# A change to a kernel

A Trainium2 kernel in raw Bass. Each change is traced through the code before it is run; then its result is given, and at the end why.

## The inputs

From the reference program:

~~~python
D_MODEL = 1024
BATCH = 1
SEQ = 512
DEPTH = 2
GRID_W = 64
CTX_LEN = 256
N_MIXERS = 2
D_FF = 4 * D_MODEL
NORM_EPS = 1e-6
ROPE_THETA = 10000.0
DN_HEAD_DIM = 128
DN_HEADS = D_MODEL // DN_HEAD_DIM
DN_WIDTH = DN_HEADS * DN_HEAD_DIM
DN_PROJ = 4 * DN_WIDTH + 4 * DN_HEADS
DN_CONV_W = 5
DN_CHUNK = 64
DA_HEAD_DIM = 64
DA_HEADS = D_MODEL // (2 * DA_HEAD_DIM)
DA_V_DIM = 2 * DA_HEAD_DIM
DA_QK_WIDTH = DA_HEADS * 2 * DA_HEAD_DIM
DA_V_WIDTH = DA_HEADS * DA_V_DIM
DA_PROJ = 2 * DA_QK_WIDTH + DA_V_WIDTH
Q_BLOCK = 128
N_DN_LAYERS = (DEPTH + 1) // 2
N_DA_LAYERS = DEPTH // 2
kernel_name = 'hybrid_deltanet_diffattn_dit_block'
_drawn_inputs = setup_inputs
def setup_inputs(seed: int = 0) -> dict:
    key = jax.random.key(seed)
    ks = jax.random.split(key, 20)
    f32 = jnp.float32
    def normal(k, shape, scale):
        return jax.random.normal(k, shape, f32) * scale
    dt = jnp.exp(jax.random.uniform(ks[12], (N_DN_LAYERS, 2, DN_HEADS), f32,
                                    math.log(1e-3), math.log(1e-1)))
    return {
        'x': normal(ks[0], (BATCH, SEQ, D_MODEL), 1.0),
        'c': normal(ks[1], (BATCH, D_MODEL), 1.0),
        'ctx': normal(ks[2], (BATCH, CTX_LEN, D_MODEL), 1.0),
        'c_ctx': normal(ks[3], (D_MODEL,), 1.0),
        'ada_w': normal(ks[4], (DEPTH, D_MODEL, 6 * D_MODEL), 0.5 * D_MODEL ** -0.5),
        'ada_b': normal(ks[5], (DEPTH, 6 * D_MODEL), 0.02),
        'norm_w': 1.0 + normal(ks[6], (DEPTH, 2, D_MODEL), 0.02),
        'mlp_w1': normal(ks[7], (DEPTH, D_MODEL, D_FF), D_MODEL ** -0.5),
        'mlp_w2': normal(ks[8], (DEPTH, D_FF, D_MODEL), D_FF ** -0.5),
        'dn_w_in': normal(ks[9], (N_DN_LAYERS, D_MODEL, DN_PROJ), D_MODEL ** -0.5),
        'dn_conv': normal(ks[10], (N_DN_LAYERS, DN_CONV_W, 3 * DN_WIDTH), DN_CONV_W ** -0.5),
        'dn_a_log': jnp.log(jax.random.uniform(ks[11], (N_DN_LAYERS, 2, DN_HEADS), f32, 1.0, 16.0)),
        'dn_dt_bias': dt + jnp.log(-jnp.expm1(-dt)),
        'dn_out_norm': 1.0 + normal(ks[13], (N_DN_LAYERS, DN_HEAD_DIM), 0.02),
        'dn_w_out': normal(ks[14], (N_DN_LAYERS, DN_WIDTH, D_MODEL), DN_WIDTH ** -0.5),
        'da_w_qkv': normal(ks[15], (N_DA_LAYERS, D_MODEL, DA_PROJ), D_MODEL ** -0.5),
        'da_lambda': normal(ks[16], (N_DA_LAYERS, 4, DA_HEAD_DIM), 0.1),
        'da_subln': 1.0 + normal(ks[17], (N_DA_LAYERS, DA_V_DIM), 0.02),
        'da_w_out': normal(ks[18], (N_DA_LAYERS, DA_V_WIDTH, D_MODEL), DA_V_WIDTH ** -0.5),
        'final_norm': 1.0 + normal(ks[19], (D_MODEL,), 0.02),
    }
def setup_inputs(seed=0):
    import zlib
    import numpy as np
    out = dict(_drawn_inputs(seed))
    spreads = {}
    factors = {'norm_w': 3.962,
     'dn_out_norm': 8.0,
     'da_lambda': 4.396,
     'da_subln': 8.0,
     'final_norm': 2.842}
    for name, (base, spread) in spreads.items():
        noise = np.random.default_rng([zlib.crc32(name.encode()), seed]).standard_normal(out[name].shape)
        drawn = base * np.exp(spread * noise) if base else spread * noise
        out[name] = jnp.asarray(drawn.astype(out[name].dtype))
    for name, factor in factors.items():
        out[name] = (out[name] * factor).astype(out[name].dtype)
    return out
~~~

## The kernel

This version passes the check below. Parts that the changes do not touch are left out, as marked.

~~~python
from contextlib import ExitStack
import numpy as np
import concourse.bass as bass
from concourse import mybir
F32 = mybir.dt.float32
F32R = mybir.dt.float32r
ACT = mybir.ActivationFunctionType
ALU = mybir.AluOpType
AX_X = mybir.AxisListType.X
P = 128
D = 1024
KC = D // P
CTX, LAT = 256, 512
TOK = CTX + LAT
NT = TOK // P
HEADS = 8
SLOT = TOK + 4
# ... lines 18 to 20 left out
NM = 2 * NT
LATS, CTXS = slice(CTX, TOK), slice(0, CTX)
GROUPS = ((LATS, LAT, 0), (CTXS, CTX, 1))
S_DNIN, S_DNOUT, S_MLP0, S_QKV, S_DAOUT, S_MLP1, S_END = 0, 32, 40, 104, 128, 136, 200
ORDER = (tuple(range(NT)), (1, 0, 5, 4, 3, 2))
def off(c):
    return P * c + (4 if c >= 2 else 0)
def constants():
# ... lines 29 to 32 left out
        for level in range(LEVELS):
# ... lines 34 to 40 left out
    row, col = (n // 64).astype(np.float32), (n % 64).astype(np.float32)
# ... lines 42 to 45 left out
def build(nc, A):
    ctx = ExitStack()
    with ctx:
        top = [16512]
        nc_off = {}
        def at(name, shape, dt=F32, where=None):
            size = int(np.prod(shape[1:])) * 4
            if where is None:
                where = top[0]
                top[0] += (size + 31) // 32 * 32
            nc_off[name] = where
            t = nc.alloc_sbuf_tensor_at(name, shape, dt, offset=where)
            return t
        def sem(name):
            return ctx.enter_context(nc.semaphore(name))
        cst = at("cst", [P, 6, P])
        ident, ones = cst[:, 0, :], cst[:, 1, :]
# ... lines 63 to 68 stand in the diff
        vecT = at("vecT", [P, 3, P])
        mods = at("mods", [P, 2, 48, 2])
        wmod = at("wmod", [P, 4, KC, 2])
# ... lines 72 to 75 left out
        sc32 = at("sc32", [P, 4, 16])
        cT = at("cT", [P, KC, 2])
        eps, one = at("eps", [P, 1]), at("one", [P, 1])
# ... lines 79 to 85 left out
        top[0] = region_s + 12416
        adaw = [at(f"adaw{i}", [P, KC, P]) for i in range(2)]
        region_q = top[0]
        qkv = at("qkv", [P, 24, SLOT])
# ... lines 90 to 93 left out
        xin = at("xin", [P, NT, D], where=region_q)
        sqb = at("sqb", [P, KC, TOK], where=region_q + 24576)
        vecR = at("vecR", [P, 3, P], where=region_q + 49152)
        wgr = at("wgr", [P, KC, 32], where=region_q + 64000)
        wgh = at("wgh", [P, KC, 32], F32R, where=region_q + 65024)
# ... lines 99 to 122 stand in the diff
        mtmp = at("mtmp", [P, 2, TOK], where=region_q + 49152)
        msq = at("msq", [P, 2, TOK], where=region_q + 55296)
        qT = at("qT", [P, HEADS, LAT], where=region_q)
        kT = at("kT", [P, HEADS, TOK], where=region_q + 16384)
        vT = at("vT", [P, HEADS, TOK], where=region_q + 40960)
# ... lines 128 to 142 left out
        bank = ctx.enter_context(nc.psum_tensor("bank", [P, 8, 512], F32))
        pb = [bank[:, i, :] for i in range(8)]
# ... lines 145 to 149 left out
        hi_done, lo_done, proj_done, drained = sem("hi_done"), sem("lo_done"), sem("proj_done"), sem("drained")
# ... lines 151 to 153 left out
        mod_ready = sem("mod_ready")
# ... lines 155 to 158 left out
        sc_all, xT_lat, xT_ctx = sem("sc_all"), sem("xT_lat"), sem("xT_ctx")
        o_sum = [sem(f"o_sum{d}") for d in range(2)]
        ga, gv, gp = sem("ga"), sem("gv"), sem("gp")
        xr_ready, conv_step, silu_done, z_ready, zs = sem("xr_ready"), sem("conv_step"), sem("silu_done"), sem("z_ready"), [sem(f"z_stored{i}") for i in range(2)]
        x_res = sem("x_res")
        relu_done, sq_done, hid_hi, hid_lo = sem("relu_done"), sem("sq_done"), sem("hid_hi"), sem("hid_lo")
        s_lvl, s_zin = sem("s_lvl"), sem("s_zin")
        l2_sq, l2_ss, l2_sd, l2_rc, qk_ready = sem("l2_sq"), sem("l2_ss"), sem("l2_sd"), sem("l2_rc"), sem("qk_ready")
        sc_ready, gu_ready, grow_ps, eg_ready = sem("sc_ready"), sem("gu_ready"), sem("grow_ps"), sem("eg_ready")
# ... lines 168 to 173 stand in the diff
        r_ready = [sem(f"r_ready{d}") for d in range(2)]
        nu_ps = [sem(f"nu_ps{d}") for d in range(2)]
        nu_ready = [sem(f"nu_ready{d}") for d in range(2)]
        o_ps = [sem(f"o_ps{d}") for d in range(2)]
        ds_ps = [sem(f"ds_ps{d}") for d in range(2)]
        s_new = [sem(f"s_new{d}") for d in range(2)]
        head_out = sem("head_out")
# ... lines 181 to 192 left out
        def row(t, i):
            return t[:, ds(i), :].rearrange("p a n -> p (a n)")
        def bc(ap, n):
            return ap.unsqueeze(2).broadcast_to([P, ap.shape[1], n])
        def over(ap, n):
            return ap.unsqueeze(1).broadcast_to([P, n, ap.shape[1]])
        def chunks(t, c0, n):
# ... lines 200 to 210 stand in the diff
        def gate(layer, part, o, v):
            return mods[:, layer, part * KC + o, v:v + 1]
        @block.sync
        def _(sp):
            sp.dma_start(cst[:, :, :], A["cst"].rearrange("p (a n) -> p a n", a=6)).then_inc(s_cst, 16)
            sp.dma_start(vecR[0:48, 0, :], A["ada_b"][0].rearrange("(r n) -> r n", n=P)).then_inc(s_vec, 16)
            sp.dma_start(vecR[48:96, 0, :], A["ada_b"][1].rearrange("(r n) -> r n", n=P)).then_inc(s_vec, 16)
            sp.dma_start(vecR[96:128, 0, :], A["norm_w"].rearrange("i j (r n) -> (i j r) n", n=P)).then_inc(s_vec, 16)
            sp.dma_start(vecR[0:120, 1, :], A["dn_conv"][0].rearrange("w (r n) -> (w r) n", n=P)).then_inc(s_vec, 16)
            sp.dma_start(vecR[120:128, 1, :], A["final_norm"].rearrange("(r n) -> r n", n=P)).then_inc(s_vec, 16)
            sp.dma_start(vecR[0:8, 2, :], A["c"][0].rearrange("(r n) -> r n", n=P)).then_inc(s_vec, 16)
            sp.dma_start(vecR[8:16, 2, :], A["c_ctx"].rearrange("(r n) -> r n", n=P)).then_inc(s_vec, 16)
            sp.dma_start(vecR[16:17, 2, :], A["dn_out_norm"]).then_inc(s_vec, 16)
# ... lines 224 to 253 left out
            with sp.Fori(1, 8) as b:
                dnin_loads(b)
            sp.wait_ge(proj_done, S_DNOUT)
# ... lines 257 to 266 stand in the diff
                for j in range(8):
                    if j < 4:
                        src = w1[:, :, ds(blk * 1024 + 256 * j, 256)]
                    else:
                        src = w2[:, ds(blk * 8, 8), 256 * (j - 4):256 * (j - 3)]
# ... lines 272 to 297 left out
            sp.wait_ge(s_out, 64)
        @block.gpsimd
        def _(pool):
# ... lines 301 to 306 left out
                pool.memset(xr[:, t, 774:776], 0.0).then_inc(pads, 1)
            for h in range(HEADS):
                pool.wait_ge(drained, 24 + h + 1)
# ... lines 310 to 335 stand in the diff
                act.wait_ge(s_raw[slot], nth)
                if not isinstance(s, int) or s >= 2:
                    act.wait_ge(proj_done, s - 1)
                act.activation(whi[par][:, :, :], raw[slot][:, :, par * P:(par + 1) * P], ACT.Copy).then_inc(hi_done, 1)
            def split_next(s, u):
                v = u + 1
                g = (s + 1 - (v % 2)) // 2 if isinstance(s, int) else None
                slot = (v // 2) % 2
                split(s + 1, slot, v % 2, (s - u) * 4 + 16 * (v // 4 + 1))
            def norm(nu_, pre=None):
# ... lines 346 to 365 left out
                for k in range(KC):
                    act.wait_ge(xn_ready, base + k + 1)
                    for cols, n, v in groups:
                        ins = act.activation(xn[:, k % 2, cols], xn[:, k % 2, cols], ACT.Identity,
                                             scale=wmod[:, nu_, k, v:v + 1], bias=gate(layer, part, k, v))
# ... lines 371 to 385 left out
            act.activation(gtmp[:, 2, :, :], gtmp[:, 1, :, :], ACT.Exp, scale=-1.0).then_inc(ga, 1)
            act.activation(sc32[:, 2, :], sc32[:, 0, :], ACT.Exp).then_inc(ga, 1)
            act.activation(gtmp[:, 3, :, :], gates[:, :, 16:32], ACT.Exp, scale=-1.0).then_inc(ga, 1)
            act.wait_ge(ga, 1)
            act.activation(gtmp[:, 2, :, :], gtmp[:, 2, :, :], ACT.Ln, bias=one[:, 0:1]).then_inc(ga, 1)
            act.wait_ge(gv, 10)
            act.activation(allsc[:, 1, :, :], allsc[:, 0, :, :], ACT.Exp).then_inc(ga, 1)
            act.activation(allsc[:, 2, :, :], gtmp[:, 0, :, :], ACT.Exp).then_inc(ga, 1)
            act.activation(allsc[:, 3, :, :].rearrange("p a b -> p (a b)"), pb[7][:, 96:192], ACT.Exp).then_inc(ga, 1)
            def silu_row(s, par):
                act.wait_ge(conv_step, 5 * s + 5)
                act.activation(row(qkv, s), cv[:, par, :], ACT.Silu).then_inc(silu_done, 1)
# ... lines 398 to 404 stand in the diff
                    if z:
                        if s >= 26:
                            act.wait_ge(zs[u % 2], 16 * ((s - 24) // 2))
                        act.activation(zst[:, u % 2, CTXS], pb[2 * (u % 2) + 1][:, 0:CTX], ACT.Silu)
                        act.activation(zst[:, u % 2, LATS], pb[2 * (u % 2)][:, :], ACT.Silu).then_inc(drained, 1)
# ... lines 410 to 414 left out
                    act.activation(xr[:, u % 2, 2:258], pb[2 * (u % 2) + 1][:, 0:CTX], ACT.Copy)
                    act.activation(xr[:, u % 2, 262:774], pb[2 * (u % 2)][:, :], ACT.Copy).then_inc(drained, 1)
            dnin(0, first=True)
            with act.Fori(1, 6) as b:
# ... lines 419 to 467 stand in the diff
                for i in range(2):
                    ins = act.activation(qkv[:, 8 + h, 384 * i:384 * (i + 1)], pb[2 * (h % 4) + i][:, 0:384], ACT.Ln, scale=1.0 / P, bias=eps[:, 0:1])
# ... lines 470 to 475 stand in the diff
            for u in range(8):
                split_next(S_DNOUT + u, u % 4)
            norm(1, pre=S_MLP0)
            def mlp(layer, blk, last=False):
# ... lines 480 to 526 left out
            def attend(h, first=False):
# ... lines 528 to 543 left out
                for t in range(4):
                    for m in range(2):
# ... lines 546 to 549 left out
                        act.activation(pr[:, t % 2, m, :].rearrange("p (a k) -> p a k", a=2), sps[m][:, :, 0:384], ACT.Exp,
                                       scale=0.125, bias=ast[:, 2 + m, t:t + 1],
# ... lines 552 to 579 left out
        def _(dve):
            def split(s, slot, par):
                dve.wait_ge(hi_done, s + 1)
                dve.tensor_tensor(wlo[par][:, :, :], raw[slot][:, :, par * P:(par + 1) * P], whi[par][:, :, :],
                                  ALU.subtract).then_inc(lo_done, 1)
            def split_next(s, u):
                split(s + 1, ((u + 1) // 2) % 2, (u + 1) % 2)
# ... lines 587 to 611 left out
            def take_mods(layer, c0, c1, bank_, first_tile, done):
                dve.wait_ge(ada_done, done)
                n = c1 - c0
                src = pb[bank_][:, 2 * c0:2 * c1].rearrange("p (c v) -> p c v", v=2)
                dve.tensor_tensor(mods[:, layer, c0:c1, :], src, bc(vecT[:, 0, 48 * layer + c0:48 * layer + c1], 2), ALU.add).then_inc(mod_ready, 1)
            def take_wmod(i, n_mod):
                layer, part = i // 2, 3 * (i % 2) + 1
                dve.wait_ge(mod_ready, n_mod)
# ... lines 620 to 625 stand in the diff
            dve.wait_ge(vec_ready, 2)
            for k in range(KC):
                dve.wait_ge(xin_t, k + 1)
# ... lines 629 to 631 left out
            dve.tensor_tensor(wgl[:, :, :], wgr[:, :, :], wgh[:, :, :], ALU.subtract).then_inc(wg_lo, 1)
# ... lines 633 to 648 left out
            link(dve.tensor_tensor(gtmp[:, 0, :, :].rearrange("p a b -> p (a b)"), pb[7][:, 96:192],
                                   allsc[:, 0, :, :].rearrange("p a b -> p (a b)"), ALU.subtract))
            dve.wait_ge(ga, 7)
            dve.tensor_scalar(allsc[:, 1, :, :], allsc[:, 1, :, :], -1.0, None, ALU.mult).then_inc(sc_all, 1)
# ... lines 653 to 659 stand in the diff
                    if not first or u >= 2:
                        dve.wait_ge(silu_done, s - 1)
                    dve.tensor_scalar(cv[:, u % 2, :], xr[:, u % 2, 0:SLOT], vecT[:, 1, ds(s)], None, ALU.mult).then_inc(conv_step, 1)
                    for w in range(1, 5):
                        dve.wait_ge(conv_step, 5 * s + w)
                        dve.scalar_tensor_tensor(cv[:, u % 2, :], xr[:, u % 2, w:w + SLOT], vecT[:, 1, ds(24 * w + s)], cv[:, u % 2, :],
                                                 op0=ALU.mult, op1=ALU.add).then_inc(conv_step, 1)
            dnin(0, first=True)
            with dve.Fori(1, 6) as b:
                dnin(b)
            dnin(6, z=True)
# ... lines 671 to 715 stand in the diff
                        dve.tensor_tensor(Pm[:, 3 * g:3 * g + 3, :], pb[g][:, 0:384].rearrange("p (c i) -> p c i", i=P),
                                          over(lvl[:, g // 2, level, :], 3), ALU.mult).then_inc(p_ready, 1)
# ... lines 718 to 729 stand in the diff
                for t in range(NT):
# ... lines 731 to 745 stand in the diff
                            dve.tensor_tensor(o, pb[4 * d + 2][:, 0:P], o, ALU.add).then_inc(o_sum[d], 1)
                        else:
                            dve.tensor_copy(o, pb[4 * d + 2][:, 0:P]).then_inc(o_sum[d], 1)
                            seen[c] = t
# ... lines 750 to 758 stand in the diff
            dve.wait_ge(s_zin, 16)
            for h in range(HEADS):
                r = qkv[:, 8 + h, 0:TOK]
                dve.wait_ge(f_rc, h + 1)
                dve.scalar_tensor_tensor(r, qkv[:, h, 0:TOK], vecT[:, 2, 16:17], r, op0=ALU.mult, op1=ALU.mult).then_inc(f_y1, 1)
                dve.wait_ge(f_y1, h + 1)
                dve.tensor_tensor(qkv[:, h, 0:TOK], r, zin[:, h, :], ALU.mult).then_inc(f_y, 1)
# ... lines 766 to 771 stand in the diff
                for i, (cols, n, v) in enumerate(groups):
                    x = xT[:, o, cols]
                    ins = dve.scalar_tensor_tensor(x, pb[2 * (u % 2) + i][:, 0:n], gate(layer, part, o, v), x, op0=ALU.mult, op1=ALU.add)
                ins.then_inc(drained, 1)
# ... lines 776 to 884 left out
        def _(pe):
# ... lines 886 to 914 left out
            for k in range(KC):
# ... lines 916 to 918 left out
                for t in range(NT):
                    dst = pb[2 * (k % 2) + 1][:, t * P:(t + 1) * P] if t < 2 else pb[2 * (k % 2)][:, (t - 2) * P:(t - 1) * P]
# ... lines 921 to 935 left out
            def dnin(b, first=False):
                for u in range(4):
                    s = 4 * b + u
                    matmul3(u, hh, hl, GROUPS, s)
                    if first and u == 0:
                        pe.wait_ge(gv, 6)
                        for d in range(2):
                            pe.matmul(pb[7][:, 48 * d:48 * (d + 1)], CUM[d], gdec[:, :, 8 * d:8 * d + 8], start=True, stop=True)
                        pe.matmul(pb[7][:, 96:192], ones, gdec[:, :, :], start=True, stop=True).then_inc(gp, 1)
                    ada(16 + s, u % 2, (s - u) * 8 + 16 * (u // 2 + 9), 6, 16 + s)
# ... lines 946 to 1026 stand in the diff
                    pe.wait_ge(f_sd, h - 3)
                for i in range(2):
                    ins = pe.matmul(pb[2 * (h % 4) + i][:, 0:384], ones, qkv[:, 8 + h, 384 * i:384 * (i + 1)], start=True, stop=True)
# ... lines 1030 to 1122 left out
~~~

## The check

Each version is built for the chip and then run in the instruction-level simulator with its race detector on. The run must end, and the outputs must be finite and agree with the reference within bounds. A version can fail by a data race, a semaphore race, a deadlock, NaN or inf, wrong values, a read of memory that it has not written, or a refusal by the build. The simulator fills memory that was never written with NaN and refuses most reads of bytes that still belong to an earlier tile. The race detector takes semaphore waits and drains, with what follows from them, as order. Queue order serves between TensorE's matmuls and transposes, except in the row-tile case below; on another engine it does not order a compute instruction's write after an earlier compute instruction's read, whatever the distance. It also counts as data races, when nothing orders them, two engines on one PSUM bank and 32-partition quadrant, reads included; two matmuls from different row tiles of one tiling mode into one bank and quadrant; and two Pool instructions in which different Q7 cores both read or both write the same 16 partitions, the cores being counted from each operand's start partition. A wait on an engine's compute instruction covers its earlier compute instructions. Most reads of SBUF or PSUM bytes last written under another tensor's name are refused, padding included.

## Change 1, to the kernel above

~~~diff
--- before.py
+++ after.py
@@ -63,6 +63,7 @@
         CUM = (cst[:, 2, :], cst[:, 3, :])
         STRICT = (cst[:, 4, :], cst[:, 5, :])
         xT = at("xT", [P, KC, TOK])
+        region_r = top[0]
         raw = [at(f"raw{i}", [P, KC, 2 * P]) for i in range(2)]
         whi = [at(f"whi{i}", [P, KC, P], F32R) for i in range(2)]
         wlo = [at(f"wlo{i}", [P, KC, P], F32R) for i in range(2)]
@@ -99,24 +100,29 @@
         wgl = at("wgl", [P, KC, 32], F32R, where=region_q + 66048)
         top[0] = region_h
         lvl = at("lvl", [P, 2, LEVELS, P])
-        Am = at("Am", [P, NM, P])
-        TU = at("TU", [P, 2, NM, P])
+        TU = at("TU", [P, 3, NM, P])
         Pm = at("Pm", [P, NM, P])
-        QKT = at("QKT", [P, NM, P])
-        qd = at("qd", [P, NM, P])
-        kN = at("kN", [P, NT, P])
-        vN = at("vN", [P, NT, P])
-        qS = at("qS", [P, SLOT])
-        kS = at("kS", [P, SLOT])
         vS = at("vS", [P, SLOT])
-        SC = at("SC", [P, 5, 2, NT])
-        St = [at(f"S{d}", [P, P]) for d in range(2)]
         rr = [at(f"rr{d}", [P, P]) for d in range(2)]
         nu = [at(f"nu{d}", [P, P]) for d in range(2)]
         nuk = [at(f"nuk{d}", [P, P]) for d in range(2)]
-        assert top[0] <= region_q, (top[0], region_q)
+        Am, QKT, qd, kN, vN, qS, kS, l2b = [], [], [], [], [], [], [], []
+        for i in range(2):
+            if i:
+                assert top[0] <= region_q, (top[0], region_q)
+                top[0] = region_r
+            Am.append(at(f"Am{i}", [P, NM, P]))
+            qd.append(at(f"qd{i}", [P, NM, P]))
+            QKT.append(at(f"QKT{i}", [P, NM, P]))
+            kN.append(at(f"kN{i}", [P, NT, P]))
+            vN.append(at(f"vN{i}", [P, NT, P]))
+            qS.append(at(f"qS{i}", [P, SLOT]))
+            kS.append(at(f"kS{i}", [P, SLOT]))
+            l2b.append(at(f"l2b{i}", [P, 2, SLOT], where=nc_off[f"Am{i}"]))
+        SC = [at(f"SC{i}", [P, 5, 2, NT]) for i in range(2)]
+        St = [at(f"S{d}", [P, P]) for d in range(2)]
+        assert top[0] <= region_r + 32768, top[0]
         OB = vS
-        l2b = at("l2b", [P, 2, SLOT], where=nc_off["QKT"])
         zin = at("zin", [P, HEADS, TOK], where=region_q + 16 * 4 * SLOT)
         hidh = at("hidh", [P, KC, TOK], F32R, where=region_q)
         hidl = at("hidl", [P, KC, TOK], F32R, where=region_q + 24576)
@@ -168,6 +174,7 @@
         x_ready, xm_ready, dec_ready, qd_ready = sem("x_ready"), sem("xm_ready"), sem("dec_ready"), sem("qd_ready")
         vs_ready, kv_t, kv_nat, kk_ps, qk_ps = sem("vs_ready"), sem("kv_t"), sem("kv_nat"), sem("kk_ps"), sem("qk_ps")
         am_step, qkt_step, tu_init = sem("am_step"), sem("qkt_step"), sem("tu_init")
+        qkt_mask = sem("qkt_mask")
         p_ps, p_ready, x_ps, tu_ready, ub_ready = sem("p_ps"), sem("p_ready"), sem("x_ps"), sem("tu_ready"), sem("ub_ready")
         s_init = sem("s_init")
         ks_ps = [sem(f"ks_ps{d}") for d in range(2)]
@@ -200,11 +207,12 @@
             return t[:, off(c0):off(c0) + n * P].rearrange("p (c i) -> p c i", i=P)
         def kview(w):
             return w.rearrange("(k p) n -> p k n", p=P)
-        def tu_ap(g, level):
+        def tu_ap(g, level, par):
             s, d = 1 << level, g // 2
+            u = (1 + par) * NM * P
             par_t, par_u = (0, 1) if d == 0 else (1, 0)
             return bass.AP(TU[:, 0, 0, :].tensor, 3 * g * P + par_t * s,
-                           [[2 * NM * P, P], [NM * P + (par_u - par_t) * s, 2], [2 * s, 3 * P // (2 * s)], [1, s]])
+                           [[3 * NM * P, P], [u + (par_u - par_t) * s, 2], [2 * s, 3 * P // (2 * s)], [1, s]])
         def half(ap, s, par):
             return ap.rearrange("p (b two c) -> p b two c", two=2, c=s)[:, :, par, :]
         norm_tokens = {0: GROUPS, 1: GROUPS, 2: GROUPS, 3: GROUPS[:1], 4: GROUPS[:1]}
@@ -257,10 +265,11 @@
             sp.dma_start(lvl[:, :, :, :], A["lvl"].rearrange("p (d l n) -> p d l n", d=2, l=LEVELS)).then_inc(s_lvl, 16)
             w_out = kview(A["dn_w_out"][0])
             g0 = S_DNOUT // 2
+            sp.wait_ge(head_out, 1 + HEADS)
+            sp.wait_ge(tu_init, HEADS)
             for j in range(4):
                 load_w(g0 + j, j % 2, w_out[:, :, 256 * j:256 * (j + 1)])
                 if j == 1:
-                    sp.wait_ge(head_out, HEADS)
                     sp.dma_start(zin[:, :, :], zdram.rearrange("h p n -> p h n")).then_inc(s_zin, 16)
             def mlp_loads(layer, blk, g0):
                 w1, w2 = kview(A["mlp_w1"][layer]), kview(A["mlp_w2"][layer])
@@ -310,26 +319,40 @@
                 pool.dma_start(zdram[h], zst[:, h % 2, :]).then_inc(zs[h % 2], 16)
             pool.wait_ge(zs[0], 64)
             pool.wait_ge(zs[1], 64)
-            def head_prep(n, first=False):
-                if first:
-                    pool.wait_ge(silu_done, 24)
-                    pool.wait_ge(sc_all, 1)
-                    pool.wait_ge(proj_done, S_DNOUT)
-                else:
-                    pool.wait_ge(head_out, n)
+            def head_rows(n, q):
                 pool.tensor_copy(vS[:, 0:SLOT], row(qkv, 16 + n)).then_inc(vs_ready, 1)
                 for k in range(5):
-                    i = pool.tensor_copy(SC[:, k, :, :],
+                    i = pool.tensor_copy(SC[q][:, k, :, :],
                                          allsc[:, k, :, :].rearrange("p c (d h) -> p d c h", d=2)[:, :, :, ds(n)].rearrange("p d c h -> p d (c h)"))
                 i.then_inc(sc_ready, 1)
                 for d in range(2):
                     g = gdec[:, :, ds(n + 8 * d)].rearrange("p c h -> p (c h)")
-                    pool.tensor_tensor(Pm[:, d * NT:(d + 1) * NT, :], over(CUM[d], NT), bc(g, P), ALU.mult).then_inc(gu_ready, 1)
-                pool.tensor_copy(TU[:, 0, :, :], over(ident, NM))
-                pool.tensor_copy(TU[:, 1, :, :], over(ident, NM)).then_inc(tu_init, 1)
-            head_prep(0, first=True)
-            with pool.Fori(1, HEADS) as n:
-                head_prep(n)
+                    pool.tensor_tensor(QKT[q][:, d * NT:(d + 1) * NT, :], over(CUM[d], NT), bc(g, P), ALU.mult).then_inc(gu_ready, 1)
+                pool.tensor_copy(TU[:, 1 + q, :, :], over(ident, NM))
+            def head_rest(n, q):
+                pool.tensor_tensor(TU[:, 0, :, :], over(ident, NM), over(ident, NM), ALU.mult).then_inc(tu_init, 1)
+                pool.wait_ge(qkt_step, 4 * n + 4)
+                for d in range(2):
+                    m = pool.tensor_tensor(QKT[q][:, NT * d:NT * (d + 1), :], QKT[q][:, NT * d:NT * (d + 1), :], over(CUM[d], NT), ALU.mult)
+                m.then_inc(qkt_mask, 1)
+            pool.wait_ge(silu_done, 24)
+            pool.wait_ge(sc_all, 1)
+            pool.wait_ge(proj_done, S_DNOUT)
+            head_rows(0, 0)
+            head_rest(0, 0)
+            def pair(i, last=False):
+                for q in range(2):
+                    n = 2 * i + q
+                    if last and q:
+                        break
+                    pool.wait_ge(head_out, 1 + n)
+                    pool.wait_ge(kv_t, n + 1)
+                    head_rows(n + 1, 1 - q)
+                    pool.wait_ge(tu_ready, 28 * n + 28)
+                    head_rest(n + 1, 1 - q)
+            with pool.Fori(0, 3) as i:
+                pair(i)
+            pair(3, last=True)
         @block.scalar
         def _(act):
             def split(s, slot, par, nth):
@@ -398,7 +421,8 @@
             def dnin(b, first=False, z=False):
                 for u in range(4):
                     s = 4 * b + u
-                    split_next(s, u)
+                    if not (z and s == S_DNOUT - 1):
+                        split_next(s, u)
                     if not (first and u == 0) and not (z and s > 24):
                         silu_row(s - 1, (u + 1) % 2)
                     act.wait_ge(proj_done, s + 1)
@@ -419,49 +443,58 @@
                 dnin(b)
             dnin(6, z=True)
             dnin(7, z=True)
-            def head(n, first=False):
-                if first:
-                    act.wait_ge(vs_ready, 1)
-                else:
-                    act.wait_ge(head_out, n)
-                act.activation(l2b[:, 0, :], row(qkv, n), ACT.Square)
-                act.activation(l2b[:, 1, :], row(qkv, 8 + n), ACT.Square).then_inc(l2_sq, 1)
+            def prepare(n, q):
+                act.wait_ge(vs_ready, n + 1)
+                act.activation(l2b[q][:, 0, :], row(qkv, n), ACT.Square)
+                act.activation(l2b[q][:, 1, :], row(qkv, 8 + n), ACT.Square).then_inc(l2_sq, 1)
                 act.wait_ge(l2_ss, n + 1)
                 for i in range(4):
-                    ins = act.activation(l2b[:, i // 2, (i % 2) * 386:(i % 2 + 1) * 386], pb[i][:, 0:386], ACT.Ln, bias=eps[:, 0:1])
+                    ins = act.activation(l2b[q][:, i // 2, (i % 2) * 386:(i % 2 + 1) * 386], pb[4 + i][:, 0:386], ACT.Ln, bias=eps[:, 0:1])
                 ins.then_inc(l2_sd, 1)
                 act.wait_ge(l2_sd, n + 1)
-                act.activation(l2b[:, :, :], l2b[:, :, :], ACT.Exp, scale=-0.5).then_inc(l2_rc, 1)
+                act.activation(l2b[q][:, :, :], l2b[q][:, :, :], ACT.Exp, scale=-0.5).then_inc(l2_rc, 1)
                 act.wait_ge(qk_ready, 2 * n + 2)
                 for g in range(4):
                     act.wait_ge(x_ready, 4 * n + g + 1)
-                    act.activation(qd[:, 3 * g:3 * g + 3, :].rearrange("p c i -> p (c i)"), pb[4 + g][:, 0:384], ACT.Exp).then_inc(eg_ready, 1)
+                    act.activation(qd[q][:, 3 * g:3 * g + 3, :].rearrange("p c i -> p (c i)"), pb[4 + g][:, 0:384], ACT.Exp).then_inc(eg_ready, 1)
                 act.wait_ge(xm_ready, 2 * n + 1)
-                act.activation(QKT[:, :, :], QKT[:, :, :], ACT.Exp).then_inc(dec_ready, 1)
+                act.activation(QKT[q][:, :, :], QKT[q][:, :, :], ACT.Exp).then_inc(dec_ready, 1)
                 act.wait_ge(xm_ready, 2 * n + 2)
-                act.activation(Am[:, :, :], Am[:, :, :], ACT.Exp, scale=-1.0).then_inc(dec_ready, 1)
+                act.activation(Am[q][:, :, :], Am[q][:, :, :], ACT.Exp, scale=-1.0).then_inc(dec_ready, 1)
                 act.wait_ge(kv_t, n + 1)
                 for i in range(4):
-                    dst = (kN, vN)[i // 2][:, 3 * (i % 2):3 * (i % 2) + 3, :]
-                    ins = act.activation(dst.rearrange("p c i -> p (c i)"), pb[i][:, 0:384], ACT.Copy)
+                    dst = (kN, vN)[i // 2][q][:, 3 * (i % 2):3 * (i % 2) + 3, :]
+                    ins = act.activation(dst.rearrange("p c i -> p (c i)"), pb[4 + i][:, 0:384], ACT.Copy)
                 ins.then_inc(kv_nat, 1)
-                for g in range(4):
+            def recur(n, q):
+                def beta_rows(g):
                     act.wait_ge(tu_ready, 28 * n + 24 + g + 1)
                     for m in range(3 * g, 3 * g + 3):
-                        ins = act.activation(TU[:, 1, m, :], TU[:, 1, m, :], ACT.Copy, scale=SC[:, 4, m // NT, m % NT:m % NT + 1])
+                        ins = act.activation(TU[:, 1 + q, m, :], TU[:, 1 + q, m, :], ACT.Copy, scale=SC[q][:, 4, m // NT, m % NT:m % NT + 1])
                     ins.then_inc(ub_ready, 1)
+                beta_rows(0)
+                beta_rows(2)
                 for t in range(NT):
                     for d in range(2):
                         c = ORDER[d][t]
                         act.wait_ge(nu_ps[d], NT * n + t + 1)
+                        act.activation(nuk[d][:, :], pb[4 * d + 1][:, 0:P], ACT.Copy, scale=SC[q][:, 2, d, c:c + 1]).then_inc(nu_ready[d], 1)
                         act.activation(nu[d][:, :], pb[4 * d + 1][:, 0:P], ACT.Copy).then_inc(nu_ready[d], 1)
-                        act.activation(nuk[d][:, :], pb[4 * d + 1][:, 0:P], ACT.Copy, scale=SC[:, 2, d, c:c + 1]).then_inc(nu_ready[d], 1)
-            head(0, first=True)
-            with act.Fori(1, HEADS) as n:
-                head(n)
+                    if t < 2:
+                        beta_rows((3, 1)[t])
+            prepare(0, 0)
+            def pair(i, last=False):
+                prepare(2 * i + 1, 1)
+                recur(2 * i, 0)
+                if not last:
+                    prepare(2 * i + 2, 0)
+                recur(2 * i + 1, 1)
+            with act.Fori(0, 3) as i:
+                pair(i)
+            pair(3, last=True)
             for h in range(HEADS):
                 if h == 0:
-                    act.wait_ge(head_out, HEADS)
+                    act.wait_ge(head_out, 1 + HEADS)
                 act.activation(qkv[:, 8 + h, 0:TOK], qkv[:, h, 0:TOK], ACT.Square).then_inc(f_sq, 1)
             for h in range(HEADS):
                 act.wait_ge(f_ss, h + 1)
@@ -470,6 +503,7 @@
                 ins.then_inc(f_sd, 1)
                 act.wait_ge(f_sd, h + 1)
                 act.activation(qkv[:, 8 + h, 0:TOK], qkv[:, 8 + h, 0:TOK], ACT.Exp, scale=-0.5).then_inc(f_rc, 1)
+            split(S_DNOUT, 0, 0, 4 * S_DNOUT + 16)
             for h in range(HEADS):
                 act.wait_ge(f_y, h + 1)
                 act.activation(hh[:, h, :], qkv[:, h, 0:TOK], ACT.Copy).then_inc(y_hi, 1)
@@ -620,6 +654,7 @@
                 dve.scalar_tensor_tensor(wmod[:, i, :, :], mods[:, layer, part * KC:(part + 1) * KC, :], 1.0,
                                          bc(vecT[:, 0, 96 + 8 * i:104 + 8 * i], 2), op0=ALU.add, op1=ALU.mult).then_inc(a_mods, 1)
                 dve.wait_ge(a_mods, i + 1)
+            dve.memset(sc32[:, 3, 8:16], 0.0).then_inc(head_out, 1)
             dve.wait_ge(vec_t, 1)
             dve.tensor_copy(vecT[:, 0:2, :].rearrange("p a n -> p (a n)"), pb[7][:, 0:256])
             dve.tensor_copy(vecT[:, 2, 0:18], pb[7][:, 256:274]).then_inc(vec_ready, 2)
@@ -653,7 +688,8 @@
             def dnin(b, first=False, z=False):
                 for u in range(4):
                     s = 4 * b + u
-                    split_next(s, u)
+                    if not (z and s == S_DNOUT - 1):
+                        split_next(s, u)
                     if z:
                         continue
                     dve.wait_ge(drained, s + 1)
@@ -671,45 +707,42 @@
             dnin(7, z=True)
             take_mods(0, 16, 48, 6, 16, 48)
             take_wmod(1, 2)
-            def head(n, first=False):
-                dve.wait_ge(vs_ready, n + 1)
+            def unit_length(n, q):
                 dve.wait_ge(l2_rc, n + 1)
-                dve.scalar_tensor_tensor(qS[:, :], l2b[:, 0, :], float(P) ** -0.5, row(qkv, n), op0=ALU.mult, op1=ALU.mult).then_inc(qk_ready, 1)
-                dve.tensor_tensor(kS[:, :], l2b[:, 1, :], row(qkv, 8 + n), ALU.mult).then_inc(qk_ready, 1)
+                dve.scalar_tensor_tensor(qS[q][:, :], l2b[q][:, 0, :], float(P) ** -0.5, row(qkv, n), op0=ALU.mult, op1=ALU.mult).then_inc(qk_ready, 1)
+                dve.tensor_tensor(kS[q][:, :], l2b[q][:, 1, :], row(qkv, 8 + n), ALU.mult).then_inc(qk_ready, 1)
+            def exponents(n, q):
                 dve.wait_ge(sc_ready, n + 1)
+                dve.wait_ge(qk_ready, 2 * n + 2)
                 for g in range(4):
                     dve.wait_ge(grow_ps, 4 * n + g + 1)
-                    dve.tensor_tensor(Am[:, 3 * g:3 * g + 3, :], pb[4 + g][:, 0:384].rearrange("p (c i) -> p c i", i=P),
-                                      bc(SC[:, 0, g // 2, 3 * (g % 2):3 * (g % 2) + 3], P), ALU.subtract).then_inc(x_ready, 1)
+                    dve.tensor_tensor(Am[q][:, 3 * g:3 * g + 3, :], pb[4 + g][:, 0:384].rearrange("p (c i) -> p c i", i=P),
+                                      bc(SC[q][:, 0, g // 2, 3 * (g % 2):3 * (g % 2) + 3], P), ALU.subtract).then_inc(x_ready, 1)
                 dve.wait_ge(x_ready, 4 * n + 4)
-                dve.tensor_scalar(QKT[:, :, :], Am[:, :, :], 0.0, None, ALU.min).then_inc(xm_ready, 1)
+                dve.tensor_scalar(QKT[q][:, :, :], Am[q][:, :, :], 0.0, None, ALU.min).then_inc(xm_ready, 1)
                 dve.wait_ge(xm_ready, 2 * n + 1)
-                dve.tensor_scalar(Am[:, :, :], Am[:, :, :], 0.0, None, ALU.max).then_inc(xm_ready, 1)
-                dve.wait_ge(qk_ready, 2 * n + 2)
+                dve.tensor_scalar(Am[q][:, :, :], Am[q][:, :, :], 0.0, None, ALU.max).then_inc(xm_ready, 1)
+            def decayed_q(n, q):
                 dve.wait_ge(eg_ready, 4 * n + 4)
                 for d in range(2):
-                    dve.tensor_tensor(qd[:, NT * d:NT * d + 2, :], qd[:, NT * d:NT * d + 2, :], chunks(qS, 0, 2), ALU.mult)
-                    ins = dve.tensor_tensor(qd[:, NT * d + 2:NT * d + 6, :], qd[:, NT * d + 2:NT * d + 6, :], chunks(qS, 2, 4), ALU.mult)
+                    dve.tensor_tensor(qd[q][:, NT * d:NT * d + 2, :], qd[q][:, NT * d:NT * d + 2, :], chunks(qS[q], 0, 2), ALU.mult)
+                    ins = dve.tensor_tensor(qd[q][:, NT * d + 2:NT * d + 6, :], qd[q][:, NT * d + 2:NT * d + 6, :], chunks(qS[q], 2, 4), ALU.mult)
                 ins.then_inc(qd_ready, 1)
-                dve.wait_ge(kk_ps, n + 1)
-                dve.wait_ge(dec_ready, 2 * n + 2)
-                for g in range(4):
-                    dve.tensor_tensor(Am[:, 3 * g:3 * g + 3, :].rearrange("p c i -> p (c i)"), pb[4 + g % 2][:, 0:384],
-                                      Am[:, 3 * g:3 * g + 3, :].rearrange("p c i -> p (c i)"), ALU.mult).then_inc(am_step, 1)
+            def with_decay(n, q):
+                for buf, ps, b0, done in ((Am[q], kk_ps, 4, am_step), (QKT[q], qk_ps, 6, qkt_step)):
+                    dve.wait_ge(ps, n + 1)
+                    dve.wait_ge(dec_ready, 2 * n + 2)
+                    for g in range(4):
+                        x = buf[:, 3 * g:3 * g + 3, :].rearrange("p c i -> p (c i)")
+                        dve.tensor_tensor(x, pb[b0 + g % 2][:, 0:384], x, ALU.mult).then_inc(done, 1)
+            def beta_triangle(n, q):
                 dve.wait_ge(am_step, 5 * n + 4)
                 for m in range(NM):
-                    ins = dve.scalar_tensor_tensor(Am[:, m, :], Am[:, m, :], SC[:, 4, m // NT, m % NT:m % NT + 1], STRICT[m // NT],
+                    ins = dve.scalar_tensor_tensor(Am[q][:, m, :], Am[q][:, m, :], SC[q][:, 4, m // NT, m % NT:m % NT + 1], STRICT[m // NT],
                                                    op0=ALU.mult, op1=ALU.mult)
                 ins.then_inc(am_step, 1)
-                dve.wait_ge(qk_ps, n + 1)
-                for g in range(4):
-                    dve.tensor_tensor(QKT[:, 3 * g:3 * g + 3, :].rearrange("p c i -> p (c i)"), pb[6 + g % 2][:, 0:384],
-                                      QKT[:, 3 * g:3 * g + 3, :].rearrange("p c i -> p (c i)"), ALU.mult).then_inc(qkt_step, 1)
-                dve.wait_ge(qkt_step, 6 * n + 4)
-                for d in range(2):
-                    dve.tensor_tensor(QKT[:, NT * d:NT * (d + 1), :], QKT[:, NT * d:NT * (d + 1), :], over(CUM[d], NT), ALU.mult).then_inc(qkt_step, 1)
-                if first:
-                    dve.wait_ge(s_lvl, 16)
+            PIECES = {1: (unit_length,), 2: (exponents,), 3: (decayed_q,), 4: (with_decay,), 5: (beta_triangle,)}
+            def invert(n, q, prepare=True):
                 for level in range(LEVELS):
                     for g in range(4):
                         dve.wait_ge(p_ps, 28 * n + 4 * level + g + 1)
@@ -718,12 +751,16 @@
                     for g in range(4):
                         dve.wait_ge(x_ps, 28 * n + 4 * level + g + 1)
                         if level < LEVELS - 1:
-                            t = tu_ap(g, level)
-                            src = pb[4 + g][:, 0:384].rearrange("p (a b c) -> p a b c", a=2, c=1 << level)
+                            t = tu_ap(g, level, q)
+                            src = pb[g][:, 0:384].rearrange("p (a b c) -> p a b c", a=2, c=1 << level)
                             dve.tensor_tensor(t, t, src, ALU.subtract).then_inc(tu_ready, 1)
                         else:
-                            t = TU[:, 1, 3 * g:3 * g + 3, :][:, :, 64 * (1 - g // 2):64 * (2 - g // 2)]
-                            dve.tensor_tensor(t, t, pb[4 + g][:, 192:384].rearrange("p (m c) -> p m c", m=3), ALU.subtract).then_inc(tu_ready, 1)
+                            t = TU[:, 1 + q, 3 * g:3 * g + 3, :][:, :, 64 * (1 - g // 2):64 * (2 - g // 2)]
+                            dve.tensor_tensor(t, t, pb[g][:, 192:384].rearrange("p (m c) -> p m c", m=3), ALU.subtract).then_inc(tu_ready, 1)
+                    if prepare:
+                        for piece in PIECES.get(level, ()):
+                            piece(n + 1, 1 - q)
+            def recur(n, q):
                 for d in range(2):
                     dve.memset(St[d][:, :], 0.0).then_inc(s_new[d], 1)
                 seen = {}
@@ -731,15 +768,17 @@
                     for d in range(2):
                         c = ORDER[d][t]
                         dve.wait_ge(ks_ps[d], NT * n + t + 1)
-                        dve.scalar_tensor_tensor(rr[d][:, :], pb[4 * d][:, 0:P], SC[:, 1, d, c:c + 1], vN[:, c, :],
+                        dve.scalar_tensor_tensor(rr[d][:, :], pb[4 * d][:, 0:P], SC[q][:, 1, d, c:c + 1], vN[q][:, c, :],
                                                  op0=ALU.mult, op1=ALU.add).then_inc(r_ready[d], 1)
                     for d in range(2):
                         c = ORDER[d][t]
                         dve.wait_ge(ds_ps[d], NT * n + t + 1)
+                        dve.wait_ge(s_new[d], 7 * n + t + 1)
+                        dve.scalar_tensor_tensor(St[d][:, :], St[d][:, :], SC[q][:, 3, d, c:c + 1], pb[4 * d + 3][:, 0:P],
+                                                 op0=ALU.mult, op1=ALU.add).then_inc(s_new[d], 1)
+                    for d in range(2):
+                        c = ORDER[d][t]
                         dve.wait_ge(o_ps[d], NT * n + t + 1)
-                        dve.wait_ge(s_new[d], 7 * n + t + 1)
-                        dve.scalar_tensor_tensor(St[d][:, :], St[d][:, :], SC[:, 3, d, c:c + 1], pb[4 * d + 3][:, 0:P],
-                                                 op0=ALU.mult, op1=ALU.add).then_inc(s_new[d], 1)
                         o = OB[:, c * P:(c + 1) * P]
                         if c in seen:
                             dve.wait_ge(o_sum[1 - d], NT * n + seen[c] + 1)
@@ -750,9 +789,18 @@
                 for d in range(2):
                     dve.wait_ge(o_sum[d], NT * n + NT)
                 dve.tensor_scalar(qkv[:, ds(n), 0:TOK].rearrange("p a n -> p (a n)"), OB[:, 0:TOK], 1.0, None, ALU.mult).then_inc(head_out, 1)
-            head(0, first=True)
-            with dve.Fori(1, HEADS) as n:
-                head(n)
+            for level in range(1, 6):
+                for piece in PIECES[level]:
+                    piece(0, 0)
+            dve.wait_ge(s_lvl, 16)
+            def pair(i, last=False):
+                invert(2 * i, 0)
+                recur(2 * i, 0)
+                invert(2 * i + 1, 1, prepare=not last)
+                recur(2 * i + 1, 1)
+            with dve.Fori(0, 3) as i:
+                pair(i)
+            pair(3, last=True)
             def y_low(h):
                 dve.wait_ge(y_hi, h + 1)
                 dve.tensor_tensor(hl[:, h, :], qkv[:, h, 0:TOK], hh[:, h, :], ALU.subtract).then_inc(y_lo, 1)
@@ -766,6 +814,7 @@
                 if h:
                     y_low(h - 1)
             y_low(HEADS - 1)
+            split(S_DNOUT, 0, 0)
             def residual(s, o, u, layer, part, groups):
                 dve.wait_ge(proj_done, s + 1)
                 dve.wait_ge(drained, s)
@@ -946,81 +995,104 @@
             dnin(0, first=True)
             with pe.Fori(1, 8) as b:
                 dnin(b)
-            def head(n, first=False):
+            def lengths(n, q):
                 pe.wait_ge(l2_sq, n + 1)
-                if first:
-                    pe.wait_ge(drained, S_DNOUT)
-                    pe.wait_ge(mod_ready, 2)
                 for i in range(4):
-                    ins = pe.matmul(pb[i][:, 0:386], ones, l2b[:, i // 2, (i % 2) * 386:(i % 2 + 1) * 386], start=True, stop=True)
+                    ins = pe.matmul(pb[4 + i][:, 0:386], ones, l2b[q][:, i // 2, (i % 2) * 386:(i % 2 + 1) * 386], start=True, stop=True)
                 ins.then_inc(l2_ss, 1)
+            def sums(n, q):
+                pe.wait_ge(l2_sd, n + 1)
                 for g in range(4):
                     pe.wait_ge(gu_ready, 2 * n + g // 2 + 1)
-                    pe.matmul(pb[4 + g][:, 0:384], ones, Pm[:, 3 * g:3 * g + 3, :].rearrange("p c i -> p (c i)"), start=True, stop=True).then_inc(grow_ps, 1)
+                    pe.matmul(pb[4 + g][:, 0:384], ones, QKT[q][:, 3 * g:3 * g + 3, :].rearrange("p c i -> p (c i)"), start=True, stop=True).then_inc(grow_ps, 1)
+            def grams(n, q):
                 pe.wait_ge(qk_ready, 2 * n + 2)
-                for c in range(NT):
-                    pe.transpose(pb[c // 3][:, (c % 3) * P:(c % 3 + 1) * P], kS[:, off(c):off(c) + P], ident)
-                for c in range(NT):
-                    ins = pe.transpose(pb[2 + c // 3][:, (c % 3) * P:(c % 3 + 1) * P], vS[:, off(c):off(c) + P], ident)
-                ins.then_inc(kv_t, 1)
                 pe.wait_ge(eg_ready, 4 * n + 4)
                 for c in range(NT):
-                    k = kS[:, off(c):off(c) + P]
+                    k = kS[q][:, off(c):off(c) + P]
                     ins = pe.matmul(pb[4 + c // 3][:, (c % 3) * P:(c % 3 + 1) * P], k, k, start=True, stop=True)
                 ins.then_inc(kk_ps, 1)
                 for c in range(NT):
-                    ins = pe.matmul(pb[6 + c // 3][:, (c % 3) * P:(c % 3 + 1) * P], kS[:, off(c):off(c) + P], qS[:, off(c):off(c) + P], start=True, stop=True)
+                    ins = pe.matmul(pb[6 + c // 3][:, (c % 3) * P:(c % 3 + 1) * P], kS[q][:, off(c):off(c) + P], qS[q][:, off(c):off(c) + P], start=True, stop=True)
                 ins.then_inc(qk_ps, 1)
+            def token_major(n, q):
+                pe.wait_ge(am_step, 5 * n + 4)
+                pe.wait_ge(qkt_step, 4 * n + 4)
+                for c in range(NT):
+                    pe.transpose(pb[4 + c // 3][:, (c % 3) * P:(c % 3 + 1) * P], kS[q][:, off(c):off(c) + P], ident)
+                for c in range(NT):
+                    ins = pe.transpose(pb[6 + c // 3][:, (c % 3) * P:(c % 3 + 1) * P], vS[:, off(c):off(c) + P], ident)
+                ins.then_inc(kv_t, 1)
+            PIECES = {0: (lengths,), 1: (sums,), 3: (grams,), 5: (token_major,)}
+            def invert(n, q, prepare=True):
                 for level in range(LEVELS):
                     s = 1 << level
                     for g in range(4):
                         if level == 0 and g == 0:
                             pe.wait_ge(am_step, 5 * n + 5)
                             pe.wait_ge(tu_init, n + 1)
-                            pe.wait_ge(kv_nat, n + 1)
                         elif level:
                             pe.wait_ge(tu_ready, 28 * n + 4 * (level - 1) + g + 1)
                         for j in range(3):
                             m = 3 * g + j
-                            ins = pe.matmul(pb[g][:, j * P:(j + 1) * P], Am[:, m, :], TU[:, 1, m, :], start=True, stop=True)
+                            ins = pe.matmul(pb[g][:, j * P:(j + 1) * P], Am[q][:, m, :], TU[:, 1 + q, m, :], start=True, stop=True)
                         ins.then_inc(p_ps, 1)
-                    if level == 0:
-                        pe.wait_ge(qkt_step, 6 * n + 4)
                     for g in range(4):
                         pt, pu = ((0, 1), (1, 0))[g // 2]
                         pe.wait_ge(p_ready, 28 * n + 4 * level + g + 1)
                         for j in range(3):
                             m = 3 * g + j
                             if level < LEVELS - 1:
-                                pe.matmul(pb[4 + g][:, 64 * j:64 * (j + 1)].rearrange("p (b c) -> p b c", c=s), Pm[:, m, :],
+                                pe.matmul(pb[g][:, 64 * j:64 * (j + 1)].rearrange("p (b c) -> p b c", c=s), Pm[:, m, :],
                                           half(TU[:, 0, m, :], s, pt), start=True, stop=True)
-                            ins = pe.matmul(pb[4 + g][:, 192 + 64 * j:192 + 64 * (j + 1)].rearrange("p (b c) -> p b c", c=s), TU[:, 0, m, :],
+                            ins = pe.matmul(pb[g][:, 192 + 64 * j:192 + 64 * (j + 1)].rearrange("p (b c) -> p b c", c=s), TU[:, 0, m, :],
                                             half(Pm[:, m, :], s, pu), start=True, stop=True)
                         ins.then_inc(x_ps, 1)
-                pe.wait_ge(ub_ready, 4 * n + 4)
-                pe.wait_ge(qkt_step, 6 * n + 6)
-                pe.wait_ge(qd_ready, n + 1)
+                    if prepare:
+                        for piece in PIECES.get(level, ()):
+                            piece(n + 1, 1 - q)
+            def recur(n, q, ready=True):
                 for t in range(NT):
+                    if t == 0:
+                        pe.wait_ge(ub_ready, 4 * n + 2)
+                        pe.wait_ge(qkt_mask, n + 1)
+                        pe.wait_ge(qd_ready, n + 1)
+                        pe.wait_ge(kv_nat, n + (2 if ready else 1))
+                        pe.wait_ge(tu_ready, 28 * n + 28)
+                    elif t in (2, 3):
+                        pe.wait_ge(ub_ready, 4 * n + t + 1)
                     for d in range(2):
                         c = ORDER[d][t]
                         pe.wait_ge(s_new[d], 7 * n + t + 1)
-                        pe.matmul(pb[4 * d][:, 0:P], kS[:, off(c):off(c) + P], St[d][:, :], start=True, stop=True).then_inc(ks_ps[d], 1)
+                        pe.matmul(pb[4 * d][:, 0:P], kS[q][:, off(c):off(c) + P], St[d][:, :], start=True, stop=True).then_inc(ks_ps[d], 1)
                         if t:
                             pe.wait_ge(o_sum[d], NT * n + t)
-                        pe.matmul(pb[4 * d + 2][:, 0:P], St[d][:, :], qd[:, NT * d + c, :], start=True, stop=False)
+                        pe.matmul(pb[4 * d + 2][:, 0:P], St[d][:, :], qd[q][:, NT * d + c, :], start=True, stop=False)
                     for d in range(2):
                         c = ORDER[d][t]
                         pe.wait_ge(r_ready[d], NT * n + t + 1)
-                        pe.matmul(pb[4 * d + 1][:, 0:P], TU[:, 1, NT * d + c, :], rr[d][:, :], start=True, stop=True).then_inc(nu_ps[d], 1)
+                        pe.matmul(pb[4 * d + 1][:, 0:P], TU[:, 1 + q, NT * d + c, :], rr[d][:, :], start=True, stop=True).then_inc(nu_ps[d], 1)
                     for d in range(2):
                         c = ORDER[d][t]
                         pe.wait_ge(nu_ready[d], 2 * (NT * n + t) + 1)
-                        pe.matmul(pb[4 * d + 2][:, 0:P], nu[d][:, :], QKT[:, NT * d + c, :], start=False, stop=True).then_inc(o_ps[d], 1)
+                        pe.matmul(pb[4 * d + 3][:, 0:P], kN[q][:, c, :], nuk[d][:, :], start=True, stop=True).then_inc(ds_ps[d], 1)
+                    for d in range(2):
+                        c = ORDER[d][t]
                         pe.wait_ge(nu_ready[d], 2 * (NT * n + t) + 2)
-                        pe.matmul(pb[4 * d + 3][:, 0:P], kN[:, c, :], nuk[d][:, :], start=True, stop=True).then_inc(ds_ps[d], 1)
-            head(0, first=True)
-            with pe.Fori(1, HEADS) as n:
-                head(n)
+                        pe.matmul(pb[4 * d + 2][:, 0:P], nu[d][:, :], QKT[q][:, NT * d + c, :], start=False, stop=True).then_inc(o_ps[d], 1)
+            pe.wait_ge(drained, S_DNOUT)
+            pe.wait_ge(mod_ready, 2)
+            for level in (0, 1, 3, 5):
+                for piece in PIECES[level]:
+                    piece(0, 0)
+            def pair(i, last=False):
+                invert(2 * i, 0)
+                recur(2 * i, 0)
+                invert(2 * i + 1, 1, prepare=not last)
+                recur(2 * i + 1, 1, ready=not last)
+            with pe.Fori(0, 3) as i:
+                pair(i)
+            pair(3, last=True)
             for h in range(HEADS):
                 pe.wait_ge(f_sq, h + 1)
                 if h >= 4:
~~~

### Trace

1. Hunks, in order.
 - Allocation: `region_r` marks raw/whi/wlo. `Am, qd, QKT, kN, vN, qS, kS, l2b` become pairs, set 1 lying on `region_r`. `SC` is paired; `SC` and `St` move into `region_r`. `TU` gets 3 planes, and `l2b` moves onto `Am`.
 - Semaphore `qkt_mask` is new; `tu_ap` takes `par`.
 - sync: the `dn_w_out` loads now wait for `head_out` 9 and `tu_init` 8.
 - Pool: `head_rows`/`head_rest`; the cumulative-sum operand goes to `QKT`, and the CUM mask moves to Pool.
 - ACT: the split of slab 32 is deferred; `prepare`/`recur` use banks 4-7 for preparation; `nuk` comes before `nu`.
 - DVE: an early `head_out` increment; pieces of head n+1 run inside `invert(n)`; X is read from `pb[g]`; the St update precedes the o update.
 - PE: the same pieces; P and X both in banks 0-3; ds before o.

2. Space in `region_r`. raw 16384 + whi 8192 + wlo 8192 = 32768 bytes. Set 1 is 3·6144 + 2·3072 + 2·3104 = 30784; `SC` adds 2·256 and `St` 2·512, giving 32320. The assert holds with 448 bytes left. Set 0 from `region_h` comes to 7168 + 18432 + 6144 + 3104 + 3072 + 30784 = 68704; the lines that fix `region_h` are left out, so that sum cannot be compared.

3. `l2b` is 2·772·4 = 6176 bytes on `Am` of 6144. Does the 32-byte tail hurt `qd`, which comes next? The tail is read by `unit_length`, and ACT writes `qd` only after `act.wait_ge(qk_ready, 2 * n + 2)`. `qd` is fully rewritten by Exp before it is read, so no foreign bytes are read. `Am` is rewritten after `dve.wait_ge(qk_ready, 2 * n + 2)`.

4. Weights against set 1. Can a dnin slab still be live when Pool writes `SC[0]` over wlo1? Pool waits `proj_done` S_DNOUT, so the matmuls reading wlo are over, and both split guards omit slab 32 at s = 31. The deferred split's count: the old formula at s=31, u=3 gives 28·4 + 16·2 = 144, and `4 * S_DNOUT + 16` is 144. Slot 0 and parity 0 agree. sync loads raw after `head_out` 9, when head 7 has been stored.

5. `head_out` begins at 1 from the memset. Pool's `head_rows(n+1)` waits `head_out` 1+n, so heads up to n−1 are stored: for n=0 the value 1 suffices. It writes `vS`, which is also OB. `kv_t >= n+1` means v of head n was transposed. Could head n write OB before v of n+1 is transposed? PE enters `recur(n)` through `kv_nat >= n+2`, after that transposition, and DVE writes OB after `o_ps`. Ordered. For n=7, `ready=False` asks for 8, which is reached.

6. TU. `head_rows(n+1)` resets the other plane after head n−1; plane 0 is reset after `tu_ready` 28n+28, which follows the last `x_ps`. `beta_rows` order 0, 2, 3, 1: t=0 uses m=0 and 7 (groups 0, 2), t=2 uses m=2 and 11 (group 3, count 3), t=3 uses m=3 (group 1, count 4). The PE waits of 4n+2, 4n+3 and 4n+4 match.

7. Preparation banks 4-7. lengths → Ln (`l2_sd`) → sums → exponents (`x_ready`) → Exp (`eg_ready`) → grams → `am_step`/`qkt_step` → transposes → `kv_nat`. Each rewrite waits for its reader: sums waits `l2_sd`, grams waits `eg_ready`, `token_major` waits `am_step` 5n+4 and `qkt_step` 4n+4.

8. Inversion banks 0-3. X goes into `pb[g]` after `p_ready`, which DVE raises when it has read P. P of the next level waits `tu_ready` of that group. Inside one head this is closed.

9. Boundary of heads: do the level-0 P matmuls of head n+1 wait for the last reads by `recur(n)`? Take n=0. At t=5 PE issues ks into `pb[0]`/`pb[4]`, nu into `pb[1]`/`pb[5]`, ds into `pb[3]`/`pb[7]`, o into `pb[2]`/`pb[6]`. Its last waits are `nu_ready[0] >= 12` and `nu_ready[1] >= 12`. Those cover ACT's reads of `pb[1]`, and `r_ready[0] >= 6` covers DVE's read of `pb[0]`.
 DVE's t=5 reads come later: `St[0]` from `pb[3]` after `ds_ps[0] >= 6`, raising `s_new[0]` to 7; o from `pb[2]` after `o_ps[0] >= 6`, raising `o_sum[0]` to 6. In `recur`, `pe.wait_ge(o_sum[d], NT * n + t)` reaches at most 5, and `s_new` at most 7n+6.

10. Next on PE is `invert(1, 1)`. At level 0, g=0 its waits are `am_step >= 10` and `tu_init >= 2`; g=1, 2, 3 have none. `am_step` 10 was raised by `beta_triangle(1)`, a piece run in level 5 of DVE's `invert(0)`, before DVE's `recur(0)`. `tu_init` 2 comes from `head_rest(1, 1)`, whose Pool waits are `head_out >= 1` (the memset), `kv_t >= 1` and `tu_ready >= 28`, all met before the recurrence ends. Neither implies `s_new[0]` 7 or `o_sum[0]` 6.
 So the matmul into `pb[2]` for g=2 is unordered with DVE's last o read of `pb[2]`, and the one for g=3 with DVE's `pb[3]` read. The old head met this through `l2_sq`, whose ACT source waited `head_out`; that wait went. The Trainium skill's PSUM page says the chip does not arbitrate a TensorE write against a VectorE read in one bank and quadrant: it raises a collision error.

11. Could another wait close it transitively? PE's `nu_ready` comes from ACT, whose inputs are PE's `nu_ps`, and that follows DVE's `r_ready` of t=5, which DVE issues before its St and o reads. An increment before a read cannot order that read. Banks 6 and 7 are safe: `lengths` comes after `p_ready` of head 1, which DVE raises after finishing `recur(0)`. The gap is thus banks 2 and 3, at each change of head.

12. Remaining places. Early writes of `nuk` and `nu` follow `nu_ps`, and PE's earlier reads precede that count in its queue. `St` is rewritten after `ds_ps`, which covers PE's earlier St reads. The mask on Pool waits `qkt_step` 4n+4, and PE waits `qkt_mask` n+1. No cyclic wait appears: Pool's `head_rest(n+1)` needs only `invert(n)`.

13. Weighing: head 0 looks sound, and at the start of head 1 PE overwrites banks that DVE may still be reading, on every schedule without an ordering edge. The detector should report a PSUM race between PE and DVE on bank 2 or 3, before any output is compared.

Verdict before the run: it fails with a data race (chance of passing: 6 in 100).

### Result

The version failed with a data race.

~~~text
PsumBankConflict: PSUM bank conflict (core 0): DVE READ(bank) and the earlier PE WRITE(bank) both use PSUM bank 2, partitions 0-31, and nothing orders them: the earlier instruction is PE instruction #2507 and engine DVE is only synchronized with PE instructions through #2497.
Prior Instruction I-7411 :  PE Matmult out=[dt.float32@bank_set+1280:[[4096, 128], [1, 128]]] in=[dt.float32@TU_86_set+4096:[[4608, 128], [1, 128]], dt.float32@Am1_103_set+1024:[[1536, 128], [1, 128]]] start_tensor_calc=True stop_tensor_calc=True tile_size=(128, 128) tile_position=(0, 0)  update:S[p_ps]++1
Current Instruction I-3750 : DVE TensorTensor wait:S[o_sum1]>=R[DVE_tmp_3678] out=[dt.float32@vS_88_set+640:[[772, 128], [1, 128]]] in=[dt.float32@bank_set+1024:[[4096, 128], [1, 128]], dt.float32@vS_88_set+640:[[772, 128], [1, 128]]] op=AluOpType.add  update:S[o_sum0]++1
~~~

## Trying a fix

Steps 9 and 10 found it: the message's PE matmul into `bank_set+1280` (bank 2, raising `p_ps`, reading `Am1`) is a level-0 P of head 1, and DVE's read of `bank_set+1024` raises `o_sum0`. A repair must supply `s_new` and `o_sum` for both directions before the next inversion.

~~~diff
--- before.py
+++ after.py
@@ -1081,4 +1081,7 @@
                         pe.wait_ge(nu_ready[d], 2 * (NT * n + t) + 2)
                         pe.matmul(pb[4 * d + 2][:, 0:P], nu[d][:, :], QKT[q][:, NT * d + c, :], start=False, stop=True).then_inc(o_ps[d], 1)
+                for d in range(2):
+                    pe.wait_ge(s_new[d], 7 * n + 7)
+                    pe.wait_ge(o_sum[d], NT * n + NT)
             pe.wait_ge(drained, S_DNOUT)
             pe.wait_ge(mod_ready, 2)
~~~

Per head DVE raises `s_new[d]` seven times and `o_sum[d]` six, so 7n+7 and 6n+6 count its last reads of banks 3, 7, 2 and 6. DVE reaches both without any later PE instruction, so no cycle forms, and its next increments follow head n+1's inversion, after the waits. The main risk is a second fault behind this one, in the reused weight region or a left-out line; the boundary itself looks closed. Chance of passing: 80 in 100.

The patched version passed the check.

The run confirms that PE needed DVE's last reads as order; the patched version was not run on a chip. It cures the fault. "A repair must supply `s_new` and `o_sum`" for both directions is too strong. Both St updates precede the last o updates, so with the `o_sum` waits in place those on `s_new` add no order. The gap was in banks 2 and 3 alone, and banks 6 and 7 were already ordered, so by the printed code the wait on `o_sum[0]` alone would close it; that variant was not run. It gives up overlapping level-0 P of g=0 and g=1 with those reads; by the same waits, waiting just before g=2 would keep that, also not run.

## Why change 1 failed

The rule is the check's, and the Trainium skill's PSUM page gives its ground: a TensorE write and a VectorE access to one bank and quadrant need order between them, whichever columns they touch. Before the change PE's `l2_sq` wait, behind ACT's `act.wait_ge(head_out, n)`, supplied it. A chip would be exposed to the error and wrong data whenever the two overlap; not run there.

The trace in hindsight. Steps 9 and 10 decided it, and hold; step 11 rightly ruled out a transitive edge through `nu_ready`. The result confirms bank 2. The bank 3 pair is not named by the message; it follows from the same gap and is closed in the patched version by the same waits. Step 2 left the `region_h` sum open because its base is left out; the version built and ran, which settles space.

To carry over. When software pipelining drops a head-start wait and moves the next stage onto the banks of the previous one, check that the writing engine is ordered, directly or through other engines' waits, after the last trip's PSUM reads, since waits inside the loop may reach only the trip before.
